# A change to a kernel

A Trainium2 kernel in Tile. Each change is traced through the code before it is run; then its result is given, and at the end why.

## The inputs

From the reference program:

~~~python
D_MODEL = 1024
BATCH = 1
SEQ = 512
DEPTH = 2
N_A_LAYERS = max(1, DEPTH // 2)
N_B_LAYERS = DEPTH - N_A_LAYERS
SSM_GROUP = 16
SSM_GROUPS = D_MODEL // SSM_GROUP
SSM_STATE = 64
STEP_MIN = 1e-3
STEP_MAX = 1e-1
N_HEADS = 16
QK_NOPE_DIM = 64
QK_ROPE_DIM = 32
QK_DIM = QK_NOPE_DIM + QK_ROPE_DIM
V_DIM = 64
Q_LORA_RANK = 384
KV_LORA_RANK = 256
ROPE_THETA = 10000.0
Q_BLOCK = 128
D_FF = -(-8 * D_MODEL // (3 * 256)) * 256
EPS = 1e-6
NEG_INF = -1e30
kernel_name = 'yoco_s5_mla_hybrid'
~~~

The reference program's inputs, by name, type and shape:

~~~text
x: float32 [1, 512, 1024]
positions: int32 [1, 512]
mix_norm: float32 [2, 1024]
ffn_norm: float32 [2, 1024]
ffn_w_gate_up: float32 [2, 1024, 5632]
ffn_w_down: float32 [2, 2816, 1024]
ssm_w_in: float32 [1, 1024, 1024]
ssm_lambda_re: float32 [1, 64, 64]
ssm_lambda_im: float32 [1, 64, 64]
ssm_log_step: float32 [1, 64]
ssm_b_re: float32 [1, 64, 64, 16]
ssm_b_im: float32 [1, 64, 64, 16]
ssm_c_re: float32 [1, 64, 16, 64]
ssm_c_im: float32 [1, 64, 16, 64]
ssm_d: float32 [1, 1024]
ssm_w_glu: float32 [1, 1024, 2048]
kv_in_norm: float32 [1024]
mla_w_kv_a: float32 [1024, 288]
mla_kv_a_norm: float32 [256]
mla_w_kv_b: float32 [256, 2048]
mla_k_nope_norm: float32 [64]
mla_k_rope_norm: float32 [32]
mla_w_q_a: float32 [1, 1024, 384]
mla_q_a_norm: float32 [1, 384]
mla_w_q_b: float32 [1, 384, 1536]
mla_q_nope_norm: float32 [1, 64]
mla_q_rope_norm: float32 [1, 32]
mla_w_o: float32 [1, 1024, 1024]
~~~

## The kernel

This version passes the check below. Parts that the changes do not touch are left out, as marked.

~~~python
from contextlib import ExitStack
import numpy as np
import concourse.bass as bass
from concourse import mybir
F32 = mybir.dt.float32
F32R = mybir.dt.float32r
BF16 = mybir.dt.bfloat16
I32 = mybir.dt.int32
AF = mybir.ActivationFunctionType
ALU = mybir.AluOpType
AX = mybir.AxisListType
PSUM = bass.MemoryType.PSUM
P = 128
D = 1024
S = 512
KD = D // P
DFF = 2816
KF = DFF // P
T = 4
C = S // T
NPAIR = 32
NCT = 8
PPC = NPAIR // NCT
# ... lines 24 to 27 left out
MAGIC = 12582912.0
# ... lines 29 to 35 left out
INV3 = float(np.float32(1.0 / (2.0 * np.pi) - INV1 - INV2))
LN2H = _round12(np.log(2.0))
LN2L = float(np.float32(np.log(2.0) - LN2H))
TWO_PI_DOWN = float(np.nextafter(np.float32(2.0 * np.pi), np.float32(0.0)))
TWO_PI_SAFE = TWO_PI_DOWN * (1.0 - 2.0 ** -22)
def const_table():
# ... lines 42 to 48 stand in the diff
            cols["rep"][r, i, i * 32 + r] = 1.0
    cols["rep"] = cols["rep"].reshape(P, T * P)
    cols["g2mask"] = np.stack([((p // 16) % 2) == g2 for g2 in range(2)], axis=1)
    cols["kdelta"] = (p[:, None] % 16) == np.arange(16)[None, :]
    cols["causal"] = np.where(np.arange(P)[None, :] <= p[:, None], 0.0, -1e30)
    inv = np.float32(10000.0) ** (-np.arange(0, 32, 2, dtype=np.float32) / np.float32(32))
    cols["invfreq"] = np.broadcast_to(inv, (P, 16))
    cols["ones"] = np.ones((P, P))
    off, at, parts = {}, 0, []
# ... lines 58 to 61 left out
    return np.concatenate(parts, axis=1), off
_CONST, _COFF = const_table()
class Trunk:
    def __init__(self, ctx, tc, a):
        self.ctx, self.tc, self.nc, self.a = ctx, tc, tc.nc, a
        nc = self.nc
        self.const = ctx.enter_context(tc.tile_pool(name="const", bufs=1))
        self.wp = ctx.enter_context(tc.tile_pool(name="wp", bufs=1))
# ... lines 70 to 75 stand in the diff
        nc.vector.memset(self.halfpi, float(np.pi / 2))
    def c(self, n):
        lo, hi = _COFF[n]
        return self.ct[:, lo:hi]
    def s(self, n):
        lo, hi = self.soff[n]
        return self.sm[:, lo:hi]
    def banks(self, st, **tags):
        self.psp = st.enter_context(self.tc.tile_pool(name="psp", bufs=1, space=PSUM))
        self.nb = tags
    def ps(self, tag="ps"):
        return self.psp.tile([P, 512], F32, name="ps_" + tag, tag=tag, bufs=self.nb[tag])
# ... lines 88 to 107 stand in the diff
            kw = {n: d for n, d in zip(names, shape)}
            wh, wl = wh.rearrange(pat, **kw), wl.rearrange(pat, **kw)
        return wh, wl
    def mm3(self, out, lhs, rhs, start, stop):
        nc = self.nc
        (lh, ll), (rh, rl) = lhs, rhs
        nc.tensor.matmul(out=out, lhsT=lh, rhs=rh, start=start, stop=False)
        nc.tensor.matmul(out=out, lhsT=lh, rhs=rl, start=False, stop=False)
        nc.tensor.matmul(out=out, lhsT=ll, rhs=rh, start=False, stop=stop)
    def split(self, hi, lo, src, gain=None):
        nc = self.nc
        if gain is None:
            nc.scalar.activation(out=hi, in_=src, func=AF.Copy)
            nc.vector.tensor_tensor(out=lo, in0=src, in1=hi.bitcast(F32), op=ALU.subtract)
        else:
            nc.scalar.activation(out=hi, in_=src, func=AF.Copy, scale=gain)
            nc.vector.scalar_tensor_tensor(out=lo, in0=src, scalar=gain, in1=hi.bitcast(F32), op0=ALU.mult, op1=ALU.subtract)
    def rsqrt(self, pool, out, src, scale, tag):
        v = self.nc.vector
        shp = list(out.shape)
        x = pool.tile(shp, F32, name=tag + "x")
        t = pool.tile(shp, F32, name=tag + "t")
        y = pool.tile(shp, I32, name=tag + "y")
        v.tensor_scalar(out=x, in0=src, scalar1=scale, scalar2=EPS, op0=ALU.mult, op1=ALU.add)
        v.tensor_scalar(out=y, in0=x.bitcast(I32), scalar1=-0.5, scalar2=1597463007.0, op0=ALU.mult, op1=ALU.add)
        y = y.bitcast(F32)
        for k in range(3):
            v.tensor_tensor(out=t, in0=y, in1=x, op=ALU.mult)
            v.scalar_tensor_tensor(out=t, in0=t, scalar=-0.5, in1=y, op0=ALU.mult, op1=ALU.mult)
            v.scalar_tensor_tensor(out=out if k == 2 else y, in0=t, scalar=1.5, in1=y, op0=ALU.add, op1=ALU.mult)
    def round_off(self, out, src, scale=1.0):
        v = self.nc.vector
        v.tensor_scalar(out=out, in0=src, scalar1=scale, scalar2=MAGIC, op0=ALU.mult, op1=ALU.add)
        v.tensor_scalar(out=out, in0=out, scalar1=-MAGIC, scalar2=None, op0=ALU.add)
# ... lines 142 to 182 left out
    def sincos(self, pool, sin, cos, turns, tag):
        nc = self.nc
        t = pool.tile(list(turns.shape), F32, name=tag + "abs", bufs=1)
        nc.scalar.activation(out=sin, in_=turns, func=AF.Sin, scale=TWO_PI_SAFE)
        nc.scalar.activation(out=t, in_=turns, func=AF.Abs)
        nc.scalar.activation(out=cos, in_=t, func=AF.Sin, scale=-TWO_PI_SAFE, bias=self.halfpi)
    def load(self):
        nc, a = self.nc, self.a
        nc.sync.dma_start(out=self.sm, in_=a["smalls"])
        for k in range(KD):
# ... lines 193 to 222 stand in the diff
            eng.tensor_tensor(out=out, in0=x, in1=y, op=op)
        M_, A_, S_ = ALU.mult, ALU.add, ALU.subtract
        lr, li = self.s("lam_re"), self.s("lam_im")
        step, decay, rho = t32("step"), t32("decay"), t32("rho")
        self.exp_exact(sp, step, self.s("log_step"), "e")
# ... lines 228 to 237 left out
        phi = t32("phi")
        tt(phi, F4, s1, A_)
        phh = sp.tile([P, NPAIR], F32R, name="phh")
        phl = t32("phl")
        v.tensor_copy(out=phh, in_=phi)
        phf = phh.bitcast(F32)
        tt(phl, F4, phf, S_)
        tt(phl, phl, s1, A_)
        sn, cs = t32("sn"), t32("cs")
        self.sincos(sp, sn, cs, ph, "b")
# ... lines 248 to 253 stand in the diff
        v.memset(Ai[:, :, 0], 0.0)
        tt(Ar[:, :, 1], decay, cs, M_)
# ... lines 256 to 288 left out
        NB = 2
        Wbd = [sp.tile([P, PPC, 2, T, 2, 16], F32, name=f"Wbd{i}") for i in range(NB)]
        Obd = [sp.tile([P, PPC, 2, T, 2, 16], F32, name=f"Obd{i}") for i in range(NB)]
        Kp = [sp.tile([P, PPC, 2 * T - 1, 16], F32, name=f"Kp{i}") for i in range(NB)]
        Xr = [sp.tile([P, PPC, C], F32, name=f"Xr{i}") for i in range(NB)]
        Xi = [sp.tile([P, PPC, C], F32, name=f"Xi{i}") for i in range(NB)]
        for b in range(NB):
            g.memset(Wbd[b], 0.0)
            g.memset(Obd[b], 0.0)
# ... lines 298 to 337 stand in the diff
            nc.sync.dma_start(out=bc, in_=a["ssm_bc"][t])
            B0, B1, C0, C1 = (bc[:, :, j, :] for j in range(4))
            def bb(x, n):
# ... lines 341 to 355 stand in the diff
            tt(eb, bb(C1, T + 1), gg(Ai, T + 1), M_, g)
            tt(E[:, :, 0], ea, eb, S_)
            ea2 = cp.tile([P, PPC, T + 1, 16], F32, name="ea", bufs=1)
            eb2 = cp.tile([P, PPC, T + 1, 16], F32, name="eb", bufs=1)
            tt(ea2, bb(C0, T + 1), gg(Ai, T + 1), M_)
            tt(eb2, bb(C1, T + 1), gg(Ar, T + 1), M_, g)
            v.scalar_tensor_tensor(out=E[:, :, 1].rearrange("p a b c -> p a (b c)"), in0=ea2.rearrange("p a b c -> p a (b c)"),
# ... lines 363 to 371 stand in the diff
                                     lhsT=Wbd[b][:, pp, c, T - 1].rearrange("p a b -> p (a b)"),
                                     rhs=E[:, pp, c, 0:T].rearrange("p a b -> p (a b)"), start=c == 0, stop=c == 1)
# ... lines 374 to 380 stand in the diff
                                 start=i == 0, stop=i == T - 1)
            Tb = cp.tile([P, PPC, T, 2, 16], F32, name="Tb")
            for g2 in range(2):
                for hf in range(2):
# ... lines 385 to 476 stand in the diff
        wgu, wd = a[f"w_gu{l}"], a[f"w_down{l}"]
# ... lines 478 to 491 stand in the diff
                for half in range(2):
# ... lines 493 to 499 stand in the diff
                    nc.tensor.matmul(out=sp, lhsT=self.c("ones"), rhs=acc, start=True, stop=True)
                    with tc.tile_pool(name=f"fr{l}", bufs=1) as rp:
                        self.rsqrt(rp, rstd, sp, 1.0 / D, "fr")
                    tp = st.enter_context(tc.tile_pool(name=f"ft{l}", bufs=2))
                gt = tp.tile([P, S], F32, name="gt")
                sg = tp.tile([P, S], F32, name="sg")
# ... lines 506 to 511 left out
            for m in range(KD):
# ... lines 513 to 517 left out
                v.tensor_tensor(out=self.x[:, m], in0=self.x[:, m], in1=ps, op=ALU.add)
    def mla(self):
        tc, nc, a = self.tc, self.nc, self.a
        v, g = nc.vector, nc.gpsimd
        M_, A_, S_ = ALU.mult, ALU.add, ALU.subtract
        ident = self.c("ident")
# ... lines 524 to 536 stand in the diff
            v.tensor_copy(out=posf, in_=pos)
            ang = ip.tile([P, 4, 16], F32, name="ang")
            tt(ang, posf.unsqueeze(2).broadcast_to([P, 4, 16]), self.c("invfreq").unsqueeze(1).broadcast_to([P, 4, 16]), M_)
            _, _, ph = self.turns(ip, ang, "a")
            sn = ip.tile([P, 4, 16], F32, name="sn")
            cs = ip.tile([P, 4, 16], F32, name="cs")
            self.sincos(ip, sn, cs, ph, "a")
            tabs = {}
            for w in ("q", "k"):
                gn = self.s(w + "rope")
                for n, tab, half in (("c1", cs, 0), ("s2", sn, 1), ("s1", sn, 0), ("c2", cs, 1)):
                    z = lp.tile([P, 4, 16], F32, name=f"rt{w}{n}")
                    tt(z, tab, gn[:, 16 * half:16 * half + 16].unsqueeze(1).broadcast_to([P, 4, 16]), M_)
                    tabs[w, n] = z
            maskb = lp.tile([P, P], BF16, name="maskb")
# ... lines 552 to 572 stand in the diff
                    ch = lp.tile([P, S], F32R, name=f"{name}h{m}")
# ... lines 574 to 587 stand in the diff
                                     start=True, stop=True)
            rs = lp.tile([P, 4], F32, name="rs")
            self.rsqrt(ip, rs, cps[:, 0:4], 1.0 / D, "r1")
            rs2 = ip.tile([P, 4], F32, name="rs2")
            tt(rs2, rs, rs, M_)
            tf = lp.tile([P, 3, 4], F32, name="tf")
            tfs = lp.tile([P, 3, 4], F32, name="tfs")
            tmp = ip.tile([P, 2, 4], F32, name="tmp")
            for j, dim in enumerate((RKV, RQ)):
                v.scalar_tensor_tensor(out=tmp[:, j], in0=cps[:, 4 + 4 * j:8 + 4 * j], scalar=1.0 / dim, in1=rs2, op0=M_, op1=M_)
            tr = ip.tile([P, 2, 4], F32, name="tr")
            self.rsqrt(ip, tr, tmp, 1.0, "r2")
            tt(tf[:, 0], tr[:, 0], rs, M_)
            tt(tf[:, 1], tr[:, 1], rs, M_)
# ... lines 602 to 608 stand in the diff
            v.tensor_copy(out=kr.rearrange("p a b -> p (a b)"), in_=kps[:, 0:128])
            krs = ip.tile([P, 4, 32], F32, name="krs")
            tt(krs, kr, kr, M_)
            kss = ip.tile([P, 4], F32, name="kss")
# ... lines 613 to 618 left out
            krot = lp.tile([P, 4, 32], F32, name="krot")
            t1 = ip.tile([P, 4, 16], F32, name="t1")
            t2 = ip.tile([P, 4, 16], F32, name="t2")
            tt(t1, kr[:, :, 0:16], tabs["k", "c1"], M_)
            tt(t2, kr[:, :, 16:32], tabs["k", "s2"], M_)
            tt(krot[:, :, 0:16], t1, t2, S_)
# ... lines 625 to 634 stand in the diff
        ident = self.c("ident")
# ... lines 636 to 649 stand in the diff
            ss = qp.tile([P, 3, 4, 4], F32, name="ss")
            g.memset(Vt[:, :, :, 64:128], 0.0)
            g.tensor_copy(out=Kt[:, :, :, 64:96], in_=krot.unsqueeze(2).broadcast_to([P, 4, 4, 32]))
            quarters[qt] = (wkv, wq, Kt, Qt, Vt, ss)
        def proj_kv(qt, b):
            wkv, wq, Kt, Qt, Vt, ss = quarters[qt]
            tk = slice(b * P, (b + 1) * P)
            pk = self.ps("a")
            for k, (ch, cl) in enumerate(low["kv"]):
                self.mm3(pk, (ch[:, tk], cl[:, tk]), (wkv[0][:, k], wkv[1][:, k]), k == 0, k == 1)
            pk4 = pk.rearrange("p (a h d) -> p a h d", a=2, h=4)
            nc.scalar.activation(out=Kt[:, b, :, 0:64], in_=pk4[:, 0], func=AF.Copy)
            nc.scalar.activation(out=Vt[:, b].rearrange("p a (c d) -> p a c d", c=3)[:, :, 0::2, :],
                                 in_=pk4[:, 1].rearrange("p (a c) d -> p a c d", a=2), func=AF.Copy, scale=tf[:, 0, b:b + 1])
            sq = qp.tile([P, 4, 64], F32, name="sqk")
            tt(sq, Kt[:, b, :, 0:64], Kt[:, b, :, 0:64], M_, g)
            v.reduce_sum(out=ss[:, 0, b], in_=sq, axis=AX.X)
        def proj_q(qt, b):
            wkv, wq, Kt, Qt, Vt, ss = quarters[qt]
# ... lines 669 to 675 stand in the diff
            nc.scalar.activation(out=sq2, in_=Qt[:, b], func=AF.Square)
            v.reduce_sum(out=ss[:, 1, b], in_=sq2[:, :, 0:64], axis=AX.X)
            v.reduce_sum(out=ss[:, 2, b], in_=sq2[:, :, 64:96], axis=AX.X)
        def close_quarter(qt):
            wkv, wq, Kt, Qt, Vt, ss = quarters[qt]
            sc = qp.tile([P, 3, 4, 4], F32, name="sc")
            tt(ss, ss, tfs.unsqueeze(3).broadcast_to([P, 3, 4, 4]), M_)
            self.rsqrt(qp, sc.rearrange("p a b c -> p (a b c)"), ss.rearrange("p a b c -> p (a b c)"), 1.0, "r4")
            tt(sc, sc, tf.unsqueeze(3).broadcast_to([P, 3, 4, 4]), M_)
            def bc(j, n):
                return sc[:, j].unsqueeze(3).broadcast_to([P, 4, 4, n])
            tt(Kt[:, :, :, 0:64], Kt[:, :, :, 0:64], bc(0, 64), M_, g)
            tt(Qt[:, :, :, 64:96], Qt[:, :, :, 64:96], bc(2, 32), M_)
            q1, q2 = Qt[:, :, :, 64:80], Qt[:, :, :, 80:96]
            r1, r2, r3, r4 = (qp.tile([P, 4, 4, 16], F32, name=f"rq{j}") for j in range(4))
            for o, x, n in ((r1, q1, "c1"), (r2, q2, "s2"), (r3, q1, "s1"), (r4, q2, "c2")):
                tt(o, x, tabs["q", n].unsqueeze(2).broadcast_to([P, 4, 4, 16]), M_)
            tt(q1, r1, r2, S_)
            tt(q2, r3, r4, A_)
            tt(Qt[:, :, :, 0:64], Qt[:, :, :, 0:64], bc(1, 64), M_)
# ... lines 696 to 700 left out
            o = qp.tile([96, S], F32, name=w + "T")
# ... lines 702 to 725 left out
        def turn_p(h, kbs, eng):
            bank = self.ps("pt")
            at = 0
            for kb in kbs:
                for i in range(kb, 4):
                    nc.tensor.transpose(out=bank[:, at + (i - kb) * P:at + (i - kb + 1) * P], in_=heads[h, "p"][i][:, kb * P:(kb + 1) * P],
                                        identity=ident)
                at += S - kb * P
            pt = qp.tile([P, at], F32, name=f"pt{kbs[0]}")
# ... lines 735 to 742 left out
        def values(h):
            Vt = quarters[h // 4][4]
            e, pr = h % 2, (h % 4) // 2
            if e == 0:
                outs[h // 2] = self.ps("po")
            po = outs[h // 2]
            for kb in range(4):
                nc.tensor.matmul(out=po[:, kb * P:], lhsT=Vt[:, kb, pr, 64 * e:64 * e + 128], rhs=heads[h, "t", kb],
# ... lines 751 to 771 stand in the diff
                scores(h + 1)
            if h + 2 < H:
# ... lines 774 to 779 left out
            if e < 2 and nxt:
                proj_kv(qt + 1, 2 * e)
                proj_q(qt + 1, 2 * e)
            values(h)
            if e < 2 and nxt:
                proj_kv(qt + 1, 2 * e + 1)
# ... lines 786 to 798 stand in the diff
    return w.reshape(K // kt, kt, N).transpose(1, 0, 2)
def layout(i):
    f = {k: np.asarray(v) for k, v in i.items()}
    o = {"consts": _CONST}
    o["xT"] = f["x"][0].T.reshape(KD, P, S).transpose(1, 0, 2)
# ... lines 804 to 818 left out
    off, at, parts = {}, 0, []
# ... lines 820 to 825 left out
    o["ssm_bc"] = np.stack(bc, axis=2).reshape(NCT, PPC, P, 4, 16).transpose(0, 2, 1, 3, 4)
    w = f["ssm_w_in"][0].reshape(2, 4, P, 4, 256)
    o["w_in"] = w.transpose(3, 0, 2, 1, 4).reshape(8, P, 1024)
    def mslabs(w):
# ... lines 830 to 835 stand in the diff
        o[f"w_gu{l}"] = np.stack([w[:KF], w[KF:]], axis=1).reshape(2 * KF, P, KD * P)
        o[f"w_down{l}"] = mslabs(f["ffn_w_down"][l])
    o["positions"] = f["positions"][0].reshape(4, P).T
# ... lines 839 to 874 left out
~~~

## The check

Each version is built for the chip and then run in the instruction-level simulator with its race detector on. The run must end, and the outputs must be finite and agree with the reference within bounds. A version can fail by a data race, a semaphore race, a deadlock, NaN or inf, wrong values, a read of memory that it has not written, or a refusal by the build. The simulator fills memory that was never written with NaN and refuses most reads of bytes that still belong to an earlier tile. Tile gives a tile its slot at its first write; tiles of one tag take their slots in the order in which the code first writes them, while other ready work may be reordered; a deadlock over slots is found when the kernel is built. The race detector takes semaphore waits and drains, with what follows from them, as order. Queue order serves between TensorE's matmuls and transposes, except in the row-tile case below; on another engine it does not order a compute instruction's write after an earlier compute instruction's read, whatever the distance. It also counts as data races, when nothing orders them, two engines on one PSUM bank and 32-partition quadrant, reads included; two matmuls from different row tiles of one tiling mode into one bank and quadrant; and two Pool instructions in which different Q7 cores both read or both write the same 16 partitions, the cores being counted from each operand's start partition. A wait on an engine's compute instruction covers its earlier compute instructions. Most reads of SBUF or PSUM bytes last written under another tensor's name are refused, padding included.

## Change 1, to the kernel above

~~~diff
--- before.py
+++ after.py
@@ -42,7 +42,7 @@
     p = np.arange(P)
     cols = {}
     cols["ident"] = np.eye(P)
-    cols["kvec"] = np.broadcast_to(np.arange(C), (P, C))
+    cols["kvec"] = np.broadcast_to(np.concatenate([np.arange(16), 16 * np.arange(8)]), (P, 24))
     cols["rep"] = np.zeros((P, T, P))
     for i in range(T):
         for r in range(32):
@@ -70,6 +70,7 @@
         self.ct = self.const.tile([P, _CONST.shape[1]], F32, name="ctab")
         self.sm = self.const.tile([P, a["smalls"].shape[1]], F32, name="smalls")
         self.x = self.const.tile([P, KD, S], F32, name="x")
+        self.hp = ctx.enter_context(tc.tile_pool(name="hp", bufs=1))
         self.eps = self.const.tile([P, 1], F32, name="eps")
         nc.vector.memset(self.eps, EPS)
         self.halfpi = self.const.tile([P, 1], F32, name="halfpi")
@@ -88,20 +89,16 @@
     def weights(self, src, shape, gain=None):
         nc = self.nc
         cols = int(np.prod(shape))
-        w = self.wp.tile([P, 1152], F32, name="w", bufs=4)[:, :cols]
+        w = self.wp.tile([P, 1024], F32, name="w", bufs=4)[:, :cols]
         nc.sync.dma_start(out=w, in_=src)
-        wh = self.wp.tile([P, 1152], F32R, name="wh", bufs=2)[:, :cols]
-        wl = self.wp.tile([P, 1152], F32R, name="wl", bufs=2)[:, :cols]
-        if gain is None:
-            nc.scalar.activation(out=wh, in_=w, func=AF.Copy)
-            nc.vector.tensor_tensor(out=wl, in0=w, in1=wh.bitcast(F32), op=ALU.subtract)
-        else:
-            m = cols // len(gain)
-            for k, g in enumerate(gain):
-                sl = slice(k * m, (k + 1) * m)
-                nc.scalar.activation(out=wh[:, sl], in_=w[:, sl], func=AF.Copy, scale=g)
-                nc.vector.scalar_tensor_tensor(out=wl[:, sl], in0=w[:, sl], scalar=g, in1=wh[:, sl].bitcast(F32),
-                                               op0=ALU.mult, op1=ALU.subtract)
+        wh = self.wp.tile([P, 1024], F32R, name="wh", bufs=2)[:, :cols]
+        wl = self.wp.tile([P, 1024], F32R, name="wl", bufs=2)[:, :cols]
+        if gain is not None:
+            m = cols // gain.shape[1]
+            wv = w.rearrange("p (k m) -> p k m", m=m)
+            nc.gpsimd.tensor_tensor(out=wv, in0=wv, in1=gain.unsqueeze(2).broadcast_to([P, gain.shape[1], m]), op=ALU.mult)
+        nc.scalar.activation(out=wh, in_=w, func=AF.Copy)
+        nc.vector.tensor_tensor(out=wl, in0=w, in1=wh.bitcast(F32), op=ALU.subtract)
         if len(shape) > 1:
             names = "abcd"[:len(shape)]
             pat = f"p ({' '.join(names)}) -> p {' '.join(names)}"
@@ -193,30 +190,65 @@
             nc.sync.dma_start(out=self.x[:, k, :], in_=a["xT"][:, k, :])
             if k == 0:
                 nc.scalar.dma_start(out=self.ct, in_=a["consts"])
-    def sumsq(self, pool, k, acc):
+    def pair(self, k, name):
+        return [self.hp.tile([P, S], F32R, name=f"{name}{x}{k}", tag=f"h{x}{k}") for x in "hl"]
+    def sumsq(self, k, src=None, acc=None, n="acc"):
         nc = self.nc
-        sq = pool.tile([P, S], F32, name="sq", bufs=2)
-        nc.scalar.activation(out=sq, in_=self.x[:, k, :], func=AF.Square)
         if k == 0:
-            nc.vector.tensor_copy(out=acc, in_=sq)
-        else:
-            nc.vector.tensor_tensor(out=acc, in0=acc, in1=sq, op=ALU.add)
+            acc = self.hp.tile([P, S], F32, name=n)
+            nc.scalar.activation(out=acc, in_=self.x[:, k, :] if src is None else src, func=AF.Square)
+            return acc
+        sq = self.hp.tile([P, S], F32, name="sq", bufs=2)
+        nc.scalar.activation(out=sq, in_=self.x[:, k, :] if src is None else src, func=AF.Square)
+        nc.gpsimd.tensor_tensor(out=acc, in0=acc, in1=sq, op=ALU.add)
+        return acc
+    def normed(self, gain, name):
+        hs, acc = [], None
+        for k in range(KD):
+            h = self.pair(k, name)
+            self.split(h[0], h[1], self.x[:, k], None if gain is None else self.s(gain)[:, k:k + 1])
+            acc = self.sumsq(k, acc=acc)
+            hs.append(h)
+        return hs, acc
     def s5(self):
-        tc, nc = self.tc, self.nc
+        tc, nc, a = self.tc, self.nc, self.a
         with ExitStack() as st:
-            self.banks(st, ps=8)
+            self.banks(st, x=4, g=4)
             zp = st.enter_context(tc.tile_pool(name="s5z", bufs=1))
             with ExitStack() as inner:
-                zh, zl = self.s5_core(inner, zp)
-            self.glu(zp, zh, zl)
+                zs, gps = self.s5_core(inner, zp)
+            for m in range(KD):
+                if m >= 2:
+                    gps = []
+                    for gsel in range(2):
+                        w = self.weights(a["w_glu"][2 * m + gsel], (KD, P))
+                        ps = self.ps("x")
+                        for k in range(KD):
+                            self.mm3(ps, (w[0][:, k], w[1][:, k]), zs[k], k == 0, k == KD - 1)
+                        gps.append(ps)
+                val, gate = gps[2 * m:2 * m + 2] if m < 2 else gps
+                sg = zp.tile([P, S], F32, name="sg", bufs=2)
+                nc.scalar.activation(out=sg, in_=gate, func=AF.Sigmoid)
+                nc.vector.tensor_tensor(out=sg, in0=val, in1=sg, op=ALU.mult)
+                nc.vector.tensor_tensor(out=self.x[:, m], in0=self.x[:, m], in1=sg, op=ALU.add)
     def s5_core(self, st, zp):
         tc, nc, a = self.tc, self.nc, self.a
         v, g = nc.vector, nc.gpsimd
-        p1 = st.enter_context(tc.tile_pool(name="s5a", bufs=1))
         sp = st.enter_context(tc.tile_pool(name="s5s", bufs=1))
-        hh = [zp.tile([P, T, C], F32R, name=f"hh{k}") for k in range(KD)]
-        hl = [zp.tile([P, T, C], F32R, name=f"hl{k}") for k in range(KD)]
-        U = p1.tile([P, NPAIR, T, 2, 16], F32, name="U")
+        hs, acc = [], None
+        for k in range(KD):
+            h = self.pair(k, "s")
+            self.split(*[z.rearrange("p (i c) -> p i c", i=T) for z in h], self.x[:, k].rearrange("p (c i) -> p i c", i=T),
+                       self.s("mix0")[:, k:k + 1])
+            hs.append([z.rearrange("p (i c) -> p i c", i=T) for z in h])
+            acc = self.sumsq(k, acc=acc)
+        w_in = {0: [self.weights(a["w_in"][hf], (4, 256)) for hf in range(2)]}
+        rs = sp.tile([P, T], F32, name="rs")
+        ssp = self.ps("x")
+        for i in range(T):
+            nc.tensor.matmul(out=ssp[:, i:i + 1], lhsT=acc.rearrange("p (c i) -> p i c", i=T)[:, i, :],
+                             rhs=self.c("ones")[:, 0:1], start=True, stop=True)
+        self.rsqrt(sp, rs, ssp[:, 0:T], 1.0 / D, "n")
         def t32(n):
             return sp.tile([P, NPAIR], F32, name=n)
         def tt(out, x, y, op, eng=v):
@@ -248,6 +280,23 @@
         self.exp_exact(sp, decay, ls, "e")
         v.tensor_scalar(out=ls4, in0=ls, scalar1=float(T), scalar2=None, op0=M_)
         self.exp_exact(sp, rho, ls4, "e")
+        tb = ExitStack()
+        tp = tb.enter_context(tc.tile_pool(name="s5t", bufs=1))
+        rt = tp.tile([P, NPAIR, 24], F32, name="rt")
+        kb = self.c("kvec").unsqueeze(1).broadcast_to([P, NPAIR, 24])
+        ru = tp.tile([P, NPAIR, 24], F32, name="ru")
+        def b24(x):
+            return x.unsqueeze(2).broadcast_to([P, NPAIR, 24])
+        tt(ru, kb, b24(phi), M_)
+        self.round_off(rt, ru)
+        tt(ru, kb, b24(phf), M_)
+        tt(rt, ru, rt, S_)
+        tt(ru, kb, b24(phl), M_)
+        tt(rt, rt, ru, A_)
+        bsn = sp.tile([P, NPAIR, 24], F32, name="bsn")
+        bcs = sp.tile([P, NPAIR, 24], F32, name="bcs")
+        self.sincos(tp, bsn, bcs, rt, "r")
+        tb.close()
         Ar = sp.tile([P, NPAIR, T + 1], F32, name="Ar")
         Ai = sp.tile([P, NPAIR, T + 1], F32, name="Ai")
         v.memset(Ar[:, :, 0], 1.0)
@@ -298,40 +347,27 @@
             g.memset(Kp[b], 0.0)
             g.memset(Xr[b][:, :, 0:1], 0.0)
             g.memset(Xi[b][:, :, 0:1], 0.0)
-        ini = ExitStack()
-        ip = ini.enter_context(tc.tile_pool(name="s5i", bufs=1))
-        acc = ip.tile([P, S], F32, name="acc")
-        for k in range(KD):
-            gk = self.s("mix0")[:, k:k + 1]
-            xk = self.x[:, k, :].rearrange("p (c i) -> p i c", i=T)
-            self.split(hh[k], hl[k], xk, gk)
-            self.sumsq(ip, k, acc)
-        rs = sp.tile([P, T], F32, name="rs")
-        ssp = self.ps()
-        for i in range(T):
-            nc.tensor.matmul(out=ssp[:, i:i + 1], lhsT=acc.rearrange("p (c i) -> p i c", i=T)[:, i, :],
-                             rhs=self.c("ones")[:, 0:1], start=True, stop=True)
-        self.rsqrt(sp, rs, ssp[:, 0:T], 1.0 / D, "n")
-        ini.close()
         cp = st.enter_context(tc.tile_pool(name="s5c", bufs=2))
-        for q in range(4):
-            ws = [self.weights(a["w_in"][2 * q + hf], (4, 256)) for hf in range(2)]
-            for i2 in range(2):
-                ups = self.ps()
-                for j in range(2):
+        ident = self.c("ident")
+        Us, coef, states, zs, gps = {}, {}, {}, [], []
+        def project(half):
+            q, i2 = divmod(half, 2)
+            if q not in w_in:
+                w_in[q] = [self.weights(a["w_in"][2 * q + hf], (4, 256)) for hf in range(2)]
+            if i2 == 0:
+                Us[q] = cp.tile([P, 2 * PPC, T, 2, 16], F32, name="U")
+            ups = self.ps("x")
+            for j in range(2):
+                for k in range(KD):
+                    w = w_in[q][k // 4]
                     i = 2 * i2 + j
-                    for k in range(KD):
-                        w = ws[k // 4]
-                        self.mm3(ups[:, j * 256:(j + 1) * 256], (hh[k][:, i, :], hl[k][:, i, :]),
-                                 (w[0][:, k % 4, :], w[1][:, k % 4, :]), k == 0, k == KD - 1)
-                for j in range(2):
-                    i = 2 * i2 + j
-                    nc.scalar.activation(out=U[:, 8 * q:8 * q + 8, i, :, :],
-                                         in_=ups[:, j * 256:(j + 1) * 256].rearrange("p (a b k) -> p a b k", a=8, b=2),
-                                         func=AF.Copy, scale=rs[:, i:i + 1])
-        ident = self.c("ident")
-        zh, zl = [], []
-        for t in range(NCT):
+                    self.mm3(ups[:, j * 256:(j + 1) * 256], (hs[k][0][:, i, :], hs[k][1][:, i, :]),
+                             (w[0][:, k % 4, :], w[1][:, k % 4, :]), k == 0, k == KD - 1)
+            for j in range(2):
+                i = 2 * i2 + j
+                nc.scalar.activation(out=Us[q][:, :, i, :, :], in_=ups[:, j * 256:(j + 1) * 256].rearrange("p (a b k) -> p a b k", a=8, b=2),
+                                     func=AF.Copy, scale=rs[:, i:i + 1])
+        def coefs(t):
             pr = slice(t * PPC, (t + 1) * PPC)
             b = t % NB
             bc = cp.tile([P, PPC, 4, 16], F32, name="bc")
@@ -341,15 +377,14 @@
                 return x.unsqueeze(2).broadcast_to([P, PPC, n, 16])
             def gg(x, n):
                 return x[:, pr, :].unsqueeze(3).broadcast_to([P, PPC, n, 16])
-            ma = cp.tile([P, PPC, T, 16], F32, name="wa", tag="ea", bufs=1)
-            mb = cp.tile([P, PPC, T, 16], F32, name="wb", tag="eb", bufs=1)
+            W = cp.tile([P, PPC, 2, T, 16], F32, name="W", bufs=1)
             for c, (x, y, op) in enumerate(((B0, B1, S_), (B1, B0, A_))):
+                ma = cp.tile([P, PPC, T, 16], F32, name="wa", tag="ea", bufs=1)
+                mb = cp.tile([P, PPC, T, 16], F32, name="wb", tag="eb", bufs=1)
                 tt(ma, bb(x, T), gg(Gr, T), M_)
                 tt(mb, bb(y, T), gg(Gi, T), M_, g)
-                for g2 in range(2):
-                    h = slice(64 * g2, 64 * g2 + 64)
-                    tt(Wbd[b][h, :, c, :, g2, :], ma[h], mb[h], op, g)
-            E = cp.tile([P, PPC, 2, T + 1, 16], F32, name="E")
+                tt(W[:, :, c], ma, mb, op, g)
+            E = cp.tile([P, PPC, 2, T + 1, 16], F32, name="E", bufs=1)
             ea = cp.tile([P, PPC, T + 1, 16], F32, name="ea", bufs=1)
             eb = cp.tile([P, PPC, T + 1, 16], F32, name="eb", bufs=1)
             tt(ea, bb(C0, T + 1), gg(Ar, T + 1), M_)
@@ -363,9 +398,28 @@
                                    scalar=-1.0, in1=eb2.rearrange("p a b c -> p a (b c)"), op0=M_, op1=S_)
             for g2 in range(2):
                 h = slice(64 * g2, 64 * g2 + 64)
+                nc.scalar.activation(out=Wbd[b][h].rearrange("p a c i g k -> p (a c i) g k")[:, :, g2, :],
+                                     in_=W[h].rearrange("p a c i k -> p (a c i) k"), func=AF.Copy)
                 for c in range(2):
                     nc.scalar.activation(out=Obd[b][h, :, c, :, g2, :], in_=E[h, :, c, 1:, :], func=AF.Copy)
-            kps = self.ps()
+            Sn = cp.tile([P, PPC, C], F32, name="Sn")
+            Cs = cp.tile([P, PPC, C], F32, name="Cs")
+            t1 = cp.tile([P, PPC, C], F32, name="t1", bufs=1)
+            t2 = cp.tile([P, PPC, C], F32, name="t2", bufs=1)
+            def lo16(x):
+                return x[:, pr, 0:16].unsqueeze(2).broadcast_to([P, PPC, 8, 16])
+            def hi16(x):
+                return x[:, pr, 16:24].unsqueeze(3).broadcast_to([P, PPC, 8, 16])
+            for o, x, y in ((Cs, bcs, bcs), (t1, bsn, bsn), (Sn, bsn, bcs), (t2, bcs, bsn)):
+                tt(o.rearrange("p a (b c) -> p a b c", b=8), lo16(x), hi16(y), M_)
+            tt(Cs, Cs, t1, S_, g)
+            tt(Sn, Sn, t2, A_, g)
+            coef[t] = (E, Sn, Cs)
+        def matrices(t):
+            pr = slice(t * PPC, (t + 1) * PPC)
+            b = t % NB
+            E = coef[t][0]
+            kps = self.ps("x")
             for pp in range(PPC):
                 for c in range(2):
                     nc.tensor.matmul(out=kps[0:32, pp * 64:pp * 64 + 64],
@@ -374,7 +428,15 @@
             kv4 = kps[0:32, 0:256].rearrange("p (a b c) -> p a b c", a=PPC, b=T)
             v.tensor_copy(out=Kp[b][0:32, :, T:, :], in_=kv4[:, :, 1:, :])
             tt(Kp[b][0:32, :, T - 1, :], kv4[:, :, 0, :], DI[0:32, pr, :], A_)
-            tps = self.ps()
+            WT = []
+            for c in range(2):
+                ps_w = self.ps("x")
+                for pp in range(PPC):
+                    nc.tensor.transpose(out=ps_w[:, pp * P:(pp + 1) * P], in_=Wbd[b][:, pp, c].rearrange("p a b c -> p (a b c)"), identity=ident)
+                w = cp.tile([P, PPC, P], F32, name=f"WT{c}", bufs=1)
+                nc.scalar.activation(out=w.rearrange("p a b -> p (a b)"), in_=ps_w, func=AF.Copy)
+                WT.append(w)
+            tps = self.ps("x")
             for i in range(T):
                 nc.tensor.matmul(out=tps[:, 0:256], lhsT=self.c("rep")[0:32, i * P:(i + 1) * P],
                                  rhs=Kp[b][0:32, :, T - 1 - i:2 * T - 1 - i, :].rearrange("p a b c -> p a (b c)"),
@@ -385,92 +447,87 @@
                     nc.scalar.activation(out=Tb[:, :, 2 * hf:2 * hf + 2, g2, :],
                                          in_=tps[:, 0:256].rearrange("p (a b c) -> p a b c", a=PPC, b=T)[:, :, 2 * hf:2 * hf + 2, :],
                                          func=AF.Copy, scale=self.c("g2mask")[:, g2:g2 + 1])
-            rt = cp.tile([P, PPC, C], F32, name="rt", bufs=1)
-            kvec = self.c("kvec")
+            coef[t] += (WT, Tb)
+        def scan(t):
+            b = t % NB
+            _, Sn, Cs, WT, _ = coef[t]
+            uT = cp.tile([P, PPC, C], F32, name="uT")
+            ps_u = self.ps("x")
             for pp in range(PPC):
-                j = t * PPC + pp
-                v.tensor_scalar(out=rt[:, pp], in0=kvec, scalar1=phi[:, j:j + 1], scalar2=MAGIC, op0=M_, op1=A_)
-            v.tensor_scalar(out=rt, in0=rt, scalar1=-MAGIC, scalar2=None, op0=A_)
-            for pp in range(PPC):
-                j = t * PPC + pp
-                v.scalar_tensor_tensor(out=rt[:, pp], in0=kvec, scalar=phf[:, j:j + 1], in1=rt[:, pp], op0=M_, op1=S_)
-                v.scalar_tensor_tensor(out=rt[:, pp], in0=kvec, scalar=phl[:, j:j + 1], in1=rt[:, pp], op0=M_, op1=A_)
-            Sn = cp.tile([P, PPC, C], F32, name="Sn")
-            Cs = cp.tile([P, PPC, C], F32, name="Cs")
-            self.sincos(cp, Sn, Cs, rt, "r")
-            uT = cp.tile([P, PPC, C], F32, name="uT")
-            ps_u = self.ps()
-            for pp in range(PPC):
-                nc.tensor.transpose(out=ps_u[:, pp * C:(pp + 1) * C], in_=U[:, t * PPC + pp].rearrange("p a b c -> p (a b c)"), identity=ident)
+                nc.tensor.transpose(out=ps_u[:, pp * C:(pp + 1) * C],
+                                    in_=Us[t // 2][:, (t % 2) * PPC + pp].rearrange("p a b c -> p (a b c)"), identity=ident)
             nc.scalar.activation(out=uT.rearrange("p a b -> p (a b)"), in_=ps_u, func=AF.Copy)
-            WT = []
-            for c in range(2):
-                ps_w = self.ps()
-                for pp in range(PPC):
-                    nc.tensor.transpose(out=ps_w[:, pp * P:(pp + 1) * P], in_=Wbd[b][:, pp, c].rearrange("p a b c -> p (a b c)"), identity=ident)
-                w = cp.tile([P, PPC, P], F32, name=f"WT{c}")
-                nc.scalar.activation(out=w.rearrange("p a b -> p (a b)"), in_=ps_w, func=AF.Copy)
-                WT.append(w)
             V = []
             for c in range(2):
-                ps_v = self.ps()
+                ps_v = self.ps("x")
                 for pp in range(PPC):
                     nc.tensor.matmul(out=ps_v[:, pp * C:(pp + 1) * C], lhsT=WT[c][:, pp], rhs=uT[:, pp], start=True, stop=True)
                 V.append(ps_v.rearrange("p (a b) -> p a b", a=PPC))
-            ra = cp.tile([P, PPC, C], F32, name="ra")
-            rb = cp.tile([P, PPC, C], F32, name="rb")
-            rc = cp.tile([P, PPC, C], F32, name="rc")
-            rd = cp.tile([P, PPC, C], F32, name="rd")
+            ra, rb, rc, rd = (cp.tile([P, PPC, C], F32, name=n) for n in ("ra", "rb", "rc", "rd"))
             tt(ra, V[0], Cs, M_)
+            tt(rd, V[0], Sn, M_)
             tt(rb, V[1], Sn, M_)
             tt(rc, V[1], Cs, M_)
-            tt(rd, V[0], Sn, M_)
             tt(ra, ra, rb, A_, g)
             tt(rc, rc, rd, S_, g)
-            for pp in range(PPC):
-                rj = rho[:, t * PPC + pp:t * PPC + pp + 1].broadcast_to([P, C])
-                v.tensor_tensor_scan(out=ra[:, pp], data0=rj, data1=ra[:, pp], initial=0.0, op0=M_, op1=A_)
-                v.tensor_tensor_scan(out=rc[:, pp], data0=rj, data1=rc[:, pp], initial=0.0, op0=M_, op1=A_)
+            for z in (ra, rc):
+                for pp in range(PPC):
+                    rj = rho[:, t * PPC + pp:t * PPC + pp + 1].broadcast_to([P, C])
+                    v.tensor_tensor_scan(out=z[:, pp], data0=rj, data1=z[:, pp], initial=0.0, op0=M_, op1=A_)
             n = C - 1
             xr, xi = Xr[b][:, :, 1:], Xi[b][:, :, 1:]
             tt(xr, ra[:, :, :n], Cs[:, :, :n], M_)
+            tt(xi, ra[:, :, :n], Sn[:, :, :n], M_)
             tt(rb[:, :, :n], rc[:, :, :n], Sn[:, :, :n], M_)
-            tt(xi, ra[:, :, :n], Sn[:, :, :n], M_)
             tt(rd[:, :, :n], rc[:, :, :n], Cs[:, :, :n], M_)
             tt(xr, xr, rb[:, :, :n], S_, g)
             tt(xi, xi, rd[:, :, :n], A_, g)
-            ps_y = self.ps()
+            states[t] = uT
+        def outputs(t):
+            b = t % NB
+            Tb, uT = coef[t][4], states[t]
+            ps_y = self.ps("x")
             for pp in range(PPC):
                 o = ps_y[:, pp * P:(pp + 1) * P]
                 nc.tensor.matmul(out=o, lhsT=uT[:, pp], rhs=Tb[:, pp].rearrange("p a b c -> p (a b c)"), start=True, stop=False)
                 nc.tensor.matmul(out=o, lhsT=Xr[b][:, pp], rhs=Obd[b][:, pp, 0].rearrange("p a b c -> p (a b c)"), start=False, stop=False)
                 nc.tensor.matmul(out=o, lhsT=Xi[b][:, pp], rhs=Obd[b][:, pp, 1].rearrange("p a b c -> p (a b c)"), start=False, stop=True)
-            Y = cp.tile([P, T, PPC, 32], F32, name="Y")
+            Y = cp.tile([P, T, PPC, 32], F32, name="Y", bufs=1)
             nc.scalar.activation(out=Y.rearrange("p j a k -> p a j k"), in_=ps_y.rearrange("p (a j k) -> p a j k", a=PPC, j=T),
                                  func=AF.Gelu_apprx_tanh)
-            ps_z = self.ps()
+            ps_z = self.ps("x")
             for j in range(T):
                 nc.tensor.transpose(out=ps_z[:, j * C:(j + 1) * C], in_=Y[:, j].rearrange("p a k -> p (a k)"), identity=ident)
-            zv = ps_z.rearrange("p (j c) -> p c j", j=T)
-            zh.append(zp.tile([P, S], F32R, name=f"hh{t}"))
-            zl.append(zp.tile([P, S], F32R, name=f"hl{t}"))
-            self.split(zh[t].rearrange("p (c j) -> p c j", j=T), zl[t].rearrange("p (c j) -> p c j", j=T), zv)
-        return zh, zl
-    def glu(self, pool, zh, zl):
-        nc, a = self.nc, self.a
-        for m in range(KD):
-            pss = []
-            for gsel in range(2):
-                w = self.weights(a["w_glu"][2 * m + gsel], (KD, P))
-                ps = self.ps()
-                for k in range(KD):
-                    self.mm3(ps, (w[0][:, k], w[1][:, k]), (zh[k], zl[k]), k == 0, k == KD - 1)
-                pss.append(ps)
-            sg = pool.tile([P, S], F32, name="sg", bufs=2)
-            nc.scalar.activation(out=sg, in_=pss[1], func=AF.Sigmoid)
-            t = pool.tile([P, S], F32, name="sgt", bufs=2)
-            nc.vector.tensor_tensor(out=t, in0=pss[0], in1=sg, op=ALU.mult)
-            nc.vector.tensor_tensor(out=self.x[:, m], in0=self.x[:, m], in1=t, op=ALU.add)
+            z = [zp.tile([P, S], F32R, name=f"z{x}{t}") for x in "hl"] if t < 2 else self.pair(t - 2, "z")
+            self.split(*[y.rearrange("p (c j) -> p c j", j=T) for y in z], ps_z.rearrange("p (j c) -> p c j", j=T))
+            zs.append(z)
+        def partial(k):
+            if k == 0:
+                gps.extend(self.ps("g") for _ in range(4))
+            w = self.weights(a["w_glu4"][k], (4, P))
+            for m in range(4):
+                self.mm3(gps[m], (w[0][:, m], w[1][:, m]), zs[k], k == 0, k == KD - 1)
+        coefs(0)
+        coefs(1)
+        project(0)
+        project(1)
+        matrices(0)
+        scan(0)
+        for t in range(NCT):
+            if t + 1 < NCT:
+                matrices(t + 1)
+            if t < 3:
+                project(2 * t + 2)
+                project(2 * t + 3)
+            if t + 1 < NCT:
+                scan(t + 1)
+            if t > 0:
+                partial(t - 1)
+            outputs(t)
+            if t + 2 < NCT:
+                coefs(t + 2)
+        partial(NCT - 1)
+        return zs, gps
     def ffn(self, l):
         tc, nc, a = self.tc, self.nc, self.a
         v = nc.vector
@@ -478,14 +535,9 @@
         with ExitStack() as st:
             self.banks(st, ps=8)
             fp = st.enter_context(tc.tile_pool(name=f"ffn{l}", bufs=1))
-            hh = [fp.tile([P, S], F32R, name=f"fh{k}") for k in range(KD)]
-            hl = [fp.tile([P, S], F32R, name=f"fl{k}") for k in range(KD)]
             ah = [fp.tile([P, S], F32R, name=f"ah{k}") for k in range(KF)]
             al = [fp.tile([P, S], F32R, name=f"al{k}") for k in range(KF)]
-            acc = fp.tile([P, S], F32, name="acc")
-            for k in range(KD):
-                self.split(hh[k], hl[k], self.x[:, k], self.s(f"ffn{l}")[:, k:k + 1])
-                self.sumsq(fp, k, acc)
+            hs, acc = self.normed(f"ffn{l}", "f")
             rstd = fp.tile([P, S], F32, name="rstd")
             for j in range(KF):
                 pss = []
@@ -493,7 +545,7 @@
                     w = self.weights(wgu[2 * j + half], (KD, P))
                     ps = self.ps()
                     for k in range(KD):
-                        self.mm3(ps, (w[0][:, k], w[1][:, k]), (hh[k], hl[k]), k == 0, k == KD - 1)
+                        self.mm3(ps, (w[0][:, k], w[1][:, k]), hs[k], k == 0, k == KD - 1)
                     pss.append(ps)
                 if j == 0:
                     sp = self.ps()
@@ -524,13 +576,11 @@
         def tt(out, x, y, op, eng=v):
             eng.tensor_tensor(out=out, in0=x, in1=y, op=op)
         with ExitStack() as st:
-            mp = st.enter_context(tc.tile_pool(name="mla", bufs=1))
-            hh = [mp.tile([P, S], F32R, name=f"mh{k}") for k in range(KD)]
-            hl = [mp.tile([P, S], F32R, name=f"ml{k}") for k in range(KD)]
-            ini, pst = ExitStack(), ExitStack()
-            self.banks(pst, ps=8)
+            self.banks(st, s=3, pt=2, po=1, a=2)
+            hs, acc = self.normed(None, "m")
             lp = st.enter_context(tc.tile_pool(name="mlal", bufs=1))
-            ip = ini.enter_context(tc.tile_pool(name="mlai", bufs=1))
+            self.qp = st.enter_context(tc.tile_pool(name="mlaq", bufs=2))
+            ip = st.enter_context(tc.tile_pool(name="mlai", bufs=1))
             pos = ip.tile([P, 4], I32, name="pos")
             nc.scalar.dma_start(out=pos, in_=a["positions"])
             posf = ip.tile([P, 4], F32, name="posf")
@@ -552,21 +602,17 @@
             identb = lp.tile([P, P], BF16, name="identb")
             g.tensor_copy(out=maskb, in_=self.c("causal"))
             g.tensor_copy(out=identb, in_=ident)
-            acc = ip.tile([P, S], F32, name="acc")
-            for k in range(KD):
-                self.split(hh[k], hl[k], self.x[:, k])
-                self.sumsq(ip, k, acc)
             low = {}
             sacc = {}
             kr_raw = ip.tile([32, S], F32, name="krraw")
             for name, gain, gn, nt in (("q", "mix1", "qa", 3), ("kr", "kvin", None, 1), ("kv", "kvin", "kva", 2)):
                 M = 32 if name == "kr" else P
-                gains = [self.s(gain)[:, k:k + 1] for k in range(KD)]
+                gains = self.s(gain)
                 for m in range(nt):
                     w = self.weights(a["w_" + name + "_a"][m], (KD, M), gains)
-                    ps = self.ps()
+                    ps = self.ps("a")
                     for k in range(KD):
-                        self.mm3(ps[0:M], (w[0][:, k], w[1][:, k]), (hh[k], hl[k]), k == 0, k == KD - 1)
+                        self.mm3(ps[0:M], (w[0][:, k], w[1][:, k]), hs[k], k == 0, k == KD - 1)
                     if name == "kr":
                         nc.scalar.activation(out=kr_raw, in_=ps[0:32], func=AF.Copy)
                         continue
@@ -574,14 +620,8 @@
                     cl = lp.tile([P, S], F32R, name=f"{name}l{m}")
                     self.split(ch, cl, ps, self.s(gn)[:, m:m + 1])
                     low.setdefault(name, []).append((ch, cl))
-                    sq = ip.tile([P, S], F32, name="sq", bufs=2)
-                    nc.scalar.activation(out=sq, in_=ps, func=AF.Square)
-                    if m == 0:
-                        sacc[name] = ip.tile([P, S], F32, name=name + "acc")
-                        g.tensor_copy(out=sacc[name], in_=sq)
-                    else:
-                        tt(sacc[name], sacc[name], sq, A_, g)
-            cps = self.ps()
+                    sacc[name] = self.sumsq(m, ps, sacc.get(name), name + "acc")
+            cps = self.ps("s")
             for j, z in enumerate((acc, sacc["kv"], sacc["q"])):
                 for b in range(4):
                     nc.tensor.matmul(out=cps[:, 4 * j + b:4 * j + b + 1], lhsT=z[:, b * P:(b + 1) * P], rhs=self.c("ones")[:, 0:1],
@@ -602,7 +642,7 @@
             v.tensor_copy(out=tf[:, 2], in_=tf[:, 1])
             for j, dim in enumerate((64, 64, 32)):
                 v.scalar_tensor_tensor(out=tfs[:, j], in0=tf[:, j], scalar=1.0 / dim, in1=tf[:, j], op0=M_, op1=M_)
-            kps = self.ps()
+            kps = self.ps("s")
             for b in range(4):
                 nc.tensor.transpose(out=kps[:, 32 * b:32 * b + 32], in_=kr_raw[:, b * P:(b + 1) * P], identity=ident[0:32, 0:32])
             kr = ip.tile([P, 4, 32], F32, name="kr")
@@ -625,10 +665,8 @@
             tt(t1, kr[:, :, 0:16], tabs["k", "s1"], M_)
             tt(t2, kr[:, :, 16:32], tabs["k", "c2"], M_)
             tt(krot[:, :, 16:32], t1, t2, A_)
-            ini.close()
-            pst.close()
-            self.attention(st, mp, low, krot, tabs, tf, tfs, maskb, identb)
-    def attention(self, st, mp, low, krot, tabs, tf, tfs, maskb, identb):
+            self.attention(low, krot, tabs, tf, tfs, maskb, identb)
+    def attention(self, low, krot, tabs, tf, tfs, maskb, identb):
         tc, nc, a = self.tc, self.nc, self.a
         v, g = nc.vector, nc.gpsimd
         M_, A_, S_ = ALU.mult, ALU.add, ALU.subtract
@@ -636,14 +674,13 @@
         scale = 96.0 ** -0.5
         def tt(out, x, y, op, eng=v):
             eng.tensor_tensor(out=out, in0=x, in1=y, op=op)
-        qp = st.enter_context(tc.tile_pool(name="mlaq", bufs=2))
-        pst = ExitStack()
-        self.banks(pst, s=3, pt=2, po=1, a=2)
-        oh, ol = [], []
+        qp = self.qp
+        os = []
         quarters, heads, outs = {}, {}, {}
         def open_quarter(qt):
             wkv = self.weights(a["w_kv_b"][qt], (2, 512))
-            wq = self.weights(a["w_q_b"][qt], (3, 384))
+            wq = [self.weights(a["w_q_b"][qt][:, 384 * k0:384 * k1], (k1 - k0, 384)) for k0, k1 in ((0, 2), (2, 3))]
+            wq = [[w[j][:, k] for j in range(2)] for w, k in ((wq[0], 0), (wq[0], 1), (wq[1], 0))]
             Kt = qp.tile([P, 4, 4, 96], F32, name="Kt")
             Qt = qp.tile([P, 4, 4, 96], F32, name="Qt")
             Vt = qp.tile([P, 4, 2, 192], F32, name="Vt")
@@ -669,7 +706,7 @@
             tk = slice(b * P, (b + 1) * P)
             pq = self.ps("a")[:, 0:384]
             for k, (ch, cl) in enumerate(low["q"]):
-                self.mm3(pq, (ch[:, tk], cl[:, tk]), (wq[0][:, k], wq[1][:, k]), k == 0, k == 2)
+                self.mm3(pq, (ch[:, tk], cl[:, tk]), wq[k], k == 0, k == 2)
             pq3 = pq.rearrange("p (h d) -> p h d", h=4)
             nc.scalar.activation(out=Qt[:, b], in_=pq3, func=AF.Copy)
             sq2 = qp.tile([P, 4, 96], F32, name="sqq")
@@ -751,21 +788,21 @@
                                  start=e == 0 and kb == 0, stop=e == 1 and kb == 3)
             if e == 1:
                 j = h // 2
-                oh.append(mp.tile([P, S], F32R, name=f"mh{j}"))
-                ol.append(mp.tile([P, S], F32R, name=f"ml{j}"))
-                self.split(oh[j], ol[j], po)
-        open_quarter(0)
-        for b in range(4):
-            proj_kv(0, b)
-            proj_q(0, b)
-        close_quarter(0)
+                os.append(self.pair(j, "o"))
+                self.split(os[j][0], os[j][1], po)
+        for qt in range(2):
+            open_quarter(qt)
+            for b in range(4):
+                proj_kv(qt, b)
+                proj_q(qt, b)
+            close_quarter(qt)
         for h in range(2):
             turn(h, "q")
             turn(h, "k")
         scores(0)
         for h in range(H):
             qt, e = divmod(h, 4)
-            nxt = qt + 1 < 4
+            nxt = 1 < qt + 1 < 4
             if e == 0 and nxt:
                 open_quarter(qt + 1)
             if h + 1 < H:
@@ -786,13 +823,11 @@
                 proj_q(qt + 1, 2 * e + 1)
                 if e == 1:
                     close_quarter(qt + 1)
-        pst.close()
-        self.banks(st, ps=8)
         for m in range(KD):
             w = self.weights(a["w_o"][m], (KD, P))
-            ps = self.ps()
+            ps = self.ps(("s", "s", "s", "pt", "pt", "a", "a", "s")[m])
             for k in range(KD):
-                self.mm3(ps, (w[0][:, k], w[1][:, k]), (oh[k], ol[k]), k == 0, k == KD - 1)
+                self.mm3(ps, (w[0][:, k], w[1][:, k]), os[k], k == 0, k == KD - 1)
             tt(self.x[:, m], self.x[:, m], ps, A_)
 def kmaj(w, kt=P):
     K, N = w.shape
@@ -830,6 +865,7 @@
         K, N = w.shape
         return w.reshape(K // P, P, N // P, P).transpose(2, 1, 0, 3).reshape(N // P, P, (K // P) * P)
     g = mslabs(f["ssm_w_glu"][0])
+    o["w_glu4"] = np.stack([g[0], g[KD], g[1], g[KD + 1]]).reshape(4, P, KD, P).transpose(2, 1, 0, 3).reshape(KD, P, 4 * P)
     o["w_glu"] = np.stack([g[:KD], g[KD:]], axis=1).reshape(2 * KD, P, KD * P)
     for l in range(2):
         w = mslabs(f["ffn_w_gate_up"][l])
~~~

### Trace

1. Hunks in order:
- `kvec` shrinks to 24 columns.
- Pool `hp` is added.
- `weights` tiles go from 1152 to 1024 columns. `w` keeps 4 slots, `wh` and `wl` 2 each. The gain becomes a Pool multiply.
- `pair` and `normed` are new and `sumsq` is rewritten, with tags `hh0..7` and `hl0..7`.
- `s5` uses PSUM tags `x=4, g=4`. Its core becomes `project`, `coefs`, `matrices`, `scan`, `outputs`, `partial`.
- Rotation tables `bsn`/`bcs` are built from 24 columns.
- `ffn` uses `normed`.
- `mla` opens `s=3, pt=2, po=1, a=2` at once, with `ip` and `qp` kept open.
- `open_quarter` loads w_q_b in two pieces. Quarters 0 and 1 are projected up front.
- The output projection picks banks from a tuple.
- `layout` adds `w_glu4`.

2. Are the 24 columns a correct factorisation? Columns 0..15 hold 0..15 and columns 16..23 hold 0,16,..,112. `lo16` broadcasts over 8 and `hi16` over 16, so c = 16b + c'. `Cs` = cos·cos − sin·sin (`t1`) and `Sn` = sin·cos + cos·sin (`t2`). For c=37, b=2 and c'=5, giving 32+5. The arithmetic is right.

3. Do `z` tiles overwrite `hs` too early? `pair(t - 2, "z")` first reuses tag `hh0` in `outputs(2)`. `project(6)` and `project(7)`, the last readers of `hs`, are issued in trip t=2 before it. Outputs 2..7 take tags 0..5, so each first write follows every `hs` reader and waits for its release. Closed.

4. Do weight slots suffice in s5? `w_in[0]` takes both `wh` slots, and its last reader is `project(1)`. `project(2)` loads `w_in[1]`, last read in `project(3)`, and `project(4)` loads `w_in[2]`. `partial(0)` comes after `project(5)` and holds one slot. At t=2, `project(6)` and `project(7)` finish with `w_in[3]` before `partial(1)`. There are never three live. Closed.

5. Are the PSUM banks and partial GLU sums sound? 4 + 4 is 8 banks. `partial(k)` gives each `gps[m]` its own bank, with start at k=0 and stop at k=7, so no other group's start clears its bits. `w_glu4` stacks g[0], g[8], g[1], g[9] and becomes (8, 128, 512). Slice m is therefore value 0, gate 0, value 1, gate 1, matching `gps[2 * m:2 * m + 2]`. For m≥2, two `x` banks per trip rotate over four. `val` and `sg` feed one VectorE operation with a single PSUM input, which the Trainium skill's PSUM page allows. Closed.

6. Are the Pool operands legal? `wv` and `gain` are SBUF, and `acc`/`sq` in `sumsq` are SBUF. A PSUM `src` in `sumsq(m, ps, ...)` goes only to ScalarE. The in-place multiply reads and writes the same elements, and its output is later read by ScalarE and VectorE, which Tile orders. The first use of `Wbd` copies `W[h]` into the interleaved slots, while the zeros come from `g.memset`. Both halves are covered. Closed.

7. Space: `hp` is 32 KiB of pairs plus acc, two sq, qacc and kvacc, 42 KiB. `wp` falls by 4 KiB. In s5 the old 32 KiB of splits and 16 KiB `U` go away, while `bsn`, `bcs`, `W`, `t1`, `t2` and the smaller `U` arrive. Growth is near 1 KiB, but `smalls` and several `sp` tiles are in lines left out, so the total cannot be formed. No finding.

8. How many `wh` tiles does one quarter hold? `open_quarter(0)` now runs:
`wkv = self.weights(a["w_kv_b"][qt], (2, 512))` → wh tile A.
`wq = [self.weights(...) for k0, k1 in ((0, 2), (2, 3))]` → tile B (768 columns) and tile C (384 columns).
Indices are fine: `wq[0]` and `wq[1]` come from B, `wq[2]` from C. But `wh` has `bufs=2`, and so has `wl`. The code before had A and one wq tile, exactly two. C needs A or B released first.

9. When can A or B be released? A is read by `self.mm3(pk, ..., (wkv[0][:, k], wkv[1][:, k]), ...)` in `proj_kv(0, b)` for b=0..3. B is read in `proj_q(0, b)` for b=0..3. C is read by the k=2 trip of `self.mm3(pq, ..., wq[k], k == 0, k == 2)`, first in `proj_q(0, 0)`.
In program order the first reader of C precedes the last readers of A and B.

10. Could reordering save it, by letting all four `proj_kv` run ahead and free A? These use PSUM tag `a`, two slots, first written in code order pk0, pq0, pk1, pq1, pk2, pq2, pk3, pq3.
- pk0 takes one slot, completes, and is evacuated to `Kt` and `Vt`.
- pq0 takes a slot with its k=0 matmul from B. k=1 also runs, but k=2 waits for C, so pq0 stays held.
- pk1 takes the other slot, completes and leaves.
- pq1 takes that slot, runs k=0 and k=1, and waits for C too.
- pk2 has no slot, because both are held by pq0 and pq1.
So `proj_kv(0, 2)` and `proj_kv(0, 3)` never run and A is not released. B needs `proj_q(0, 3)`, which is further back. C needs A or B. The cycle is C → A → pk2 → pq0 → C.

11. Might another order break it? Withholding pq0 does not help, since pk1 comes after pq0's first write in its tag. The other `wh` slot cannot be spare, because A and B hold both. The four `w` slots do accept C's load, but the ScalarE copy into `wh` and the VectorE write of `wl` are what stall. The cycle holds on every schedule.

12. Remaining places: the final `ps` tuple gives s 4 uses over 3 banks, pt 2 and a 2, each read into x at once. `mm3` with `os[k]` reads pairs 0..7 made in `values`. Neither adds a fault. In the head loop, `nxt` is true for the quarters opened at qt = 1 and 2, which would meet the same three-tile load again.

13. Weighing: the s5 rework holds wherever its lines are printed, and the s5 space total stays unproved in either direction. The certain fault is three live `wh`/`wl` tiles in two slots while tag `a` offers only two banks. It is met at quarter 0 and should be found over slots when the kernel is built. The forecast is a deadlock.

Verdict before the run: it deadlocks (chance of passing: 4 in 100).

### Result

The version deadlocked.

~~~text
DeadlockException: Deadlock detected!
Tile Vt_6053 (needed by I-6055, InstMemset from kernel.py::688) is waiting for a slot of tag 'Vt' (without tag= or offset=, a tile's tag is its name) of pool 'mlaq' (bufs=2); all of that tag's slots are held by Vt_5358, Vt_5520.
Tile wh_5352 (needed by I-5354, InstActivation from kernel.py::100) is waiting for a slot of tag 'wh' (without tag= or offset=, a tile's tag is its name) of pool 'wp' (bufs=2); all of that tag's slots are held by wh_5340, wh_5346.
Tile w_6033 (needed by I-6034, InstDMACopy from kernel.py::93) is waiting for a slot of tag 'w' (without tag= or offset=, a tile's tag is its name) of pool 'wp' (bufs=4); all of that tag's slots are held by w_5350, w_5500, w_5506, w_5512.
Tile Kt_6051 (needed by I-6056, InstTensorCopy from kernel.py::689) is waiting for a slot of tag 'Kt' (without tag= or offset=, a tile's tag is its name) of pool 'mlaq' (bufs=2); all of that tag's slots are held by Kt_5356, Kt_5518.
Tile ps_a_5416 (needed by I-5417, InstMatmult from kernel.py::111) is waiting for a slot of tag 'a' of pool 'psp' (bufs=2); all of that tag's slots are held by ps_a_5374, ps_a_5401.
If the tiles on a line above must be live at the same time, raise bufs= for their tag or give some of them another tag.
  line 906, in kernel: with _tile.TileContext(nc) as tc:
~~~

## Trying a fix

Steps 8 to 11 already found it: wh_5352 is the third load of quarter 0, wh_5340 and wh_5346 hold tag `wh`, and ps_a_5374 and ps_a_5401 are the stalled Q projections that keep ps_a_5416 out. The lines on Vt_6053, Kt_6051 and w_6033 are later quarters queued behind.

~~~diff
--- before.py
+++ after.py
@@ -795,4 +795,5 @@
             for b in range(4):
                 proj_kv(qt, b)
+            for b in range(4):
                 proj_q(qt, b)
             close_quarter(qt)
@@ -816,10 +817,10 @@
             turn_p(h, (2,), v)
             if e < 2 and nxt:
-                proj_kv(qt + 1, 2 * e)
-                proj_q(qt + 1, 2 * e)
+                for b in range(2):
+                    (proj_q if e else proj_kv)(qt + 1, b)
             values(h)
             if e < 2 and nxt:
-                proj_kv(qt + 1, 2 * e + 1)
-                proj_q(qt + 1, 2 * e + 1)
+                for b in range(2, 4):
+                    (proj_q if e else proj_kv)(qt + 1, b)
                 if e == 1:
                     close_quarter(qt + 1)
~~~

All four `proj_kv` calls now take tag `a` before any `proj_q`, up front and in the head loop. They need only the first weight tile, so its `wh` and `wl` slots come free for the third load. `close_quarter` still follows every projection, and no slot or byte is added. The remaining risk is what the deadlock hid, such as a race in the reworked s5. Chance of passing: 77 in 100.

The patched version passed the check.

The run confirms that the build orders every load in the old two slots, that the SBUF total fits, and that the simulator finds no race or wrong value; the patched version was not run on a chip. The patch cures the fault. It gives up the alternation of KV and Q projections within a quarter. It mends up-front quarters and head loop together; no run tested either alone. "later quarters" is one quarter, the third.

## Why change 1 failed

A tile waits at its first write until a slot of its tag is free, and tiles of one tag are first written in code order. Both are stated behaviour of Tile. So a third live weight tile is harmless only if the releasing reads need no PSUM bank that its own readers hold. Before the change, one call loaded all 1152 columns: two weight tiles filled two slots, and the alternating projections never waited for a third.

On a chip. The build stops while the instructions are being ordered, so no program exists and nothing reaches a chip.

The trace in hindsight. The trace's forecast was right, and steps 8 to 10 decided it. Step 11 also fits, since C's load into `w` is accepted and what stalls is the copy into `wh`, on which the write of `wl` waits. Step 7 left the space total open; the patched version builds, so it fits. The first result did not reach the simulator. The passing run now bears out the races and values that steps 2 to 6 closed, for the inputs of the check. Step 12's candidate, later quarters meeting the same load, is the same fault: the patched version keeps that load and orders the head loop so that A's release waits for no Q projection.

To carry over. When one weight load is split into several calls to shrink its tile, count the tiles of that tag that must be live before the first reader can finish. Compare that count with `bufs`, and then follow which PSUM slots the half-finished accumulations hold.
